# A change to a kernel

A Trainium2 kernel in raw Bass. Each change is traced through the code before it is run; then its result is given, and at the end why.

## The inputs

From the reference program:

~~~python
D_MODEL = 1024
BATCH = 1
SEQ = 256
DEPTH = 2
HEAD_DIM = 64
BRANCH_WIDTH = D_MODEL
N_BRANCH = 3
SSM_INNER = BRANCH_WIDTH
SSM_HEAD_DIM = 64
SSM_HEADS = SSM_INNER // SSM_HEAD_DIM
SSM_GROUPS = 4
SSM_HEADS_PER_GROUP = SSM_HEADS // SSM_GROUPS
SSM_STATE = 128
SSM_CONV_DIM = SSM_INNER + 2 * SSM_GROUPS * SSM_STATE
CONV_WIDTH = 4
SSD_CHUNK = 128
SWA_HEADS = BRANCH_WIDTH // HEAD_DIM
SWA_KV_HEADS = 4
SWA_GROUP = SWA_HEADS // SWA_KV_HEADS
SWA_WINDOW = 128
SWA_BLOCK = 128
FOX_HEADS = BRANCH_WIDTH // HEAD_DIM
FOX_BLOCK = 128
ROPE_THETA = 10000.0
NORM_EPS = 1e-6
IN_SIZES = (SSM_CONV_DIM, SSM_INNER, SSM_HEADS,
            SWA_HEADS * HEAD_DIM, SWA_KV_HEADS * HEAD_DIM, SWA_KV_HEADS * HEAD_DIM, BRANCH_WIDTH,
            FOX_HEADS * HEAD_DIM, FOX_HEADS * HEAD_DIM, FOX_HEADS * HEAD_DIM, FOX_HEADS, BRANCH_WIDTH,
            N_BRANCH * D_MODEL)
N_IN = sum(IN_SIZES)
DEPTH_2 = 1
MEM_LEN = 256
SSM_WIDTH = 512
SSM_GROUP = 16
SSM_STATE_2 = 64
def setup_inputs(seed=0):
    out = dict(first_inputs(seed))
    for name, value in second_inputs(seed + 1).items():
        if name != "x":
            out[name + "_2"] = value
    return out
def setup_inputs(seed=0):
    import zlib
    import numpy as np
    out = dict(_drawn_inputs(seed))
    spreads = {}
    factors = {'sinks': 3.731,
     'g_mem_2': 8.0,
     'lam_re_2': 64.0,
     'log_dt_2': 173.504,
     'c_im_2': 28.816,
     'g_q_2': 26.126,
     'g_k_2': 35.378,
     'g_qm_2': 6.594,
     'g_km_2': 7.961,
     'b_group_2': 52.976,
     'b_expert_2': 36.951,
     'lam_im_2': 8.0,
     'b_re_2': 8.0,
     'b_im_2': 8.0,
     'c_re_2': 8.0,
     'w_glu_2': 4.385,
     'g_ffn_2': 6.909}
    for name, (base, spread) in spreads.items():
        noise = np.random.default_rng([zlib.crc32(name.encode()), seed]).standard_normal(out[name].shape)
        drawn = base * np.exp(spread * noise) if base else spread * noise
        out[name] = __import__('jax').numpy.asarray(drawn.astype(out[name].dtype))
    for name, factor in factors.items():
        out[name] = (out[name] * factor).astype(out[name].dtype)
    return out
~~~

## The kernel

This version passes the check below. Parts that the changes do not touch are left out, as marked.

~~~python
from contextlib import ExitStack
from dataclasses import dataclass
import itertools
import numpy as np
import concourse.bass as bass
from concourse import mybir
F32 = mybir.dt.float32
F32R = mybir.dt.float32r
BF16 = mybir.dt.bfloat16
I32 = mybir.dt.int32
ALU = mybir.AluOpType
ACT = mybir.ActivationFunctionType
AX = mybir.AxisListType.X
ADD, SUB, MUL, MAX, MIN = ALU.add, ALU.subtract, ALU.mult, ALU.max, ALU.min
P = 128
D = 1024
S = 256
T = S // P
KD = D // P
# ... lines 20 to 23 left out
LATER, STRUCK = 1e37, -1e38
LAYERS = 2
AHEAD = 3
PK = 2
CH = 512
# ... lines 29 to 34 left out
HEADS, HD = 16, 64
# ... lines 36 to 41 left out
ST = SG * SN // P
TOPK = min(256, S // 4)
EXP, FF = 32, 512
# ... lines 45 to 52 left out
ROWS = [rows_for(r, skip) for r, skip in zip(BLOCK_RANK, BLOCK_SKIP)]
WAYS = [P // n for n in ROWS]
LOAD = [RANKS.index(r) for r in BLOCK_RANK]
SLOTS = 2 * S
SLOT_QUARTERS = SLOTS // 256
LAST_START = [SLOTS - n for n in ROWS]
SKIP = 1048576.0
MAMBA = [2, 2, 2, 2, 1] * 2 + [1, 3, 1, 1, 1] + [1] * 9 + [1, 1, 1]
WINDOW = [3, 1, 3, 1, 1, 1] + [1] * 18 + [1]
FORGET = [1, 1] + [1] * 18 + [1]
# ... lines 63 to 71 stand in the diff
    for _ in range(head):
        next(main)
    for share in shares:
        next(side)
# ... lines 76 to 81 left out
def run(steps):
    for _ in steps:
        pass
def braid(main, **sides):
    for side, pieces in BRAID:
# ... lines 87 to 99 left out
    def __call__(self, sem, by=1):
        self.n[sem.name] = self.n.get(sem.name, 0) + by
        return self.n[sem.name]
class Own:
    def __init__(self, engine, sem):
        self.engine, self.sem, self.n = engine, sem, {}
        self.last = None
    def did(self, inst, sem=None, value=None):
        sem = self.sem if sem is None else sem
        if value is None:
            value = self.n.get(sem.name, 0) + 1
        self.n[sem.name] = value
        inst.then_inc(sem, 1)
        self.last = (sem, value)
    def prev(self):
        sem, value = self.last
        self.engine.wait_ge(sem, value)
class Banks:
    def __init__(self, slots):
        self.slots, self.at = slots, 0
    def turn(self):
        self.at += 1
        return self.slots[(self.at - 1) % len(self.slots)]
# ... lines 123 to 155 left out
def build(nc, d, out):
    ctx = ExitStack()
    with ctx:
        starts = {}
        def sb(name, cols, dt=F32):
            starts[name] = -(-nc.sbuf_base // 32) * 32
            return ctx.enter_context(nc.sbuf_tensor(name, [P, cols], dt))
        def over_tile(name, cols, tile, skip=0, dt=F32R):
            return nc.alloc_sbuf_tensor_at(name, [P, cols], dt, offset=starts[tile] + 4 * skip)
        def sem(name):
            return ctx.enter_context(nc.semaphore(name))
# ... lines 167 to 176 left out
        full = [sem(f"full{i}") for i in range(8)]
        drained = [sem(f"drained{i}") for i in range(8)]
# ... lines 179 to 185 left out
        y_a_ready, rope_ready, lf_ready, merged_ready, rot_ready, sel_ready, y_dsa_done, heads_ready, v_ready, states_ready, gelu_ready, y_ssm_done = (
            sem(n) for n in ("y_a_ready", "rope_ready", "lf_ready", "merged_ready", "rot_ready", "sel_ready", "y_dsa_done", "heads_ready",
                             "v_ready", "states_ready", "gelu_ready", "y_ssm_done"))
# ... lines 189 to 195 stand in the diff
        router_ready, gained_made, token_factor, in_counting = (sem(n) for n in ("router_ready", "gained_made", "token_factor", "in_counting"))
        order_in, order_ready, in_blocks, silu_made, hid_done = (sem(n) for n in ("order_in", "order_ready", "in_blocks", "hidden_silu", "hid_done"))
        last_in, rows_cleared, ends_summed = (sem(n) for n in ("last_in", "rows_cleared", "ends_summed"))
# ... lines 199 to 205 left out
        merged = sb("merged", T * D)
        R = [sb(f"r{i}", T * D) for i in range(11)]
# ... lines 208 to 213 left out
        scratch = [sb(f"scratch{i}", CH) for i in range(4)]
# ... lines 215 to 217 left out
        pos_f = sb("positions", T + S)
        rows2 = sb("rows2", 64 * 2 + 128 * 2 + NGRP + EXP)
        selmask = sb("selected_mask", T * S, BF16)
        bank_all = ctx.enter_context(nc.psum_tensor("bank", [P, 8 * CH], F32))
# ... lines 222 to 234 left out
        h_flat, y_flat = (over_tile(n + "_all", KD * S, n + "_hi", 0, F32) for n in ("h", "y"))
        h_all, y_all = by_k(h_flat[:, :], KD), by_k(y_flat[:, :], KD)
        spare = [over_tile(f"spare{i}", T * D, f"w_hi{i}", 0, F32) for i in range(4)] + [over_tile(f"spare_{n}", T * D, n, 0, F32) for n in ("h_lo", "y_lo")]
# ... lines 238 to 283 left out
        def cols_of(tag, w, c0, n, dst3, dcol, kind="plain", scale=None, lhs=hT, whole=False):
            got = []
# ... lines 286 to 290 left out
        def mix_of(tag, y3, n_k, wg, wp, bias, first, lhs=None, **ready):
# ... lines 292 to 295 left out
            got = []
# ... lines 297 to 302 left out
        def out_of(tag, w, ready, whole=False, scale=None):
            yk = yT
            sp = split(tag, m3, yk, KD, ready)
            sp.by_columns = True
            sp.scale = scale
            return [Chunk((tag, i), yk, w[:, n0:n0 + CH], KD, CH, "residual", split=sp if i == 0 else None, needs=sp, whole=whole, three=whole,
                          dst=lambda t, n0=n0: x3[:, t, n0:n0 + CH]) for i, n0 in enumerate(range(0, D, CH))]
# ... lines 310 to 320 left out
        state = R[10][:, 0:D]
# ... lines 322 to 335 left out
        gates_half = [over_tile(f"gates_{n}", LAYERS * G, "merged", (i + 1) * P)[:, :] for i, n in enumerate(("hi", "lo"))]
# ... lines 337 to 359 left out
        kmv = tok(R[4][:, :])
# ... lines 361 to 364 left out
        qT_m, kT_m = by_k(R[8][:, 0:D], 4), by_k(R[8][:, D:2 * D], 4)
# ... lines 366 to 371 stand in the diff
        gained = tok(R[0][:, :])
        QUARTERS = [(half, t) for half in range(2) for t in range(T)]
        e2 = {}
        e2["kmv"] = cols_of("kmv", d["w_mem_kv"], 0, 2 * CH, kmv, 0, lhs=mem_pair)
        for c in e2["kmv"]:
# ... lines 377 to 384 left out
        def mix2(i, tag, y3, wup, lhs=None, first=False, **ready):
# ... lines 386 to 389 left out
            products = [Chunk(((tag, 2), "branch", n), yk, d[wup][:, n * CH:(n + 1) * CH], 4, CH, "branch", first=first, whole=True,
                              split=sp if n == 0 else None, needs=sp, dst=lambda t, n=n: m3[:, t, n * CH:(n + 1) * CH], gate=lambda t, n=n: place(n, t)) for n in range(2)]
            return gates, products
        u2, q2, kvi2, qm2 = (cols_of(n, w2, c0, c, dst, o, **of_h) for n, c0, c, dst, o in
                             (("u2", U2, CH, u3, 0), ("q2", Q2, CH, qk, 0), ("kvi", KVI2, QM2 - KVI2, qk, CH), ("qm", QM2, CH, qm3, 0)))
        (gates_d, products_d), (gates_m, products_m) = mix2(1, "dsa", y_dsa, "w_up_dsa", first=True, heads="dsa"), mix2(2, "mem", y_m, "w_up_mem", heads="mem")
# ... lines 396 to 403 stand in the diff
                pieces.append((c.src.rearrange("p (k n) -> p k n", k=KD), c.n, KD))
# ... lines 405 to 409 left out
        for l in range(LAYERS):
            for stage in ("first", "mamba", "window", "forget", "last"):
# ... lines 412 to 418 stand in the diff
                if c.three:
# ... lines 420 to 424 left out
        def step_of(x, kind, j):
            if kind == "down":
# ... lines 427 to 433 stand in the diff
        for x in range(BLOCKS):
# ... lines 435 to 438 left out
        xs = by_k(over_tile("xs", KD * SLOTS, "r4", 0, F32)[:, :], KD)
# ... lines 440 to 448 left out
        last_by_token = scratch[1][:, :].rearrange("p (w t d s) -> p w t d s", w=2, t=T, d=2)
# ... lines 450 to 456 stand in the diff
        slots = over_tile("slots", T * SLOTS, "scratch0")[:, :].rearrange("p (t s) -> p t s", t=T)
# ... lines 458 to 465 left out
        both = chosen_bf[:, :].rearrange("p (c e) -> p c e", c=2)
# ... lines 467 to 470 left out
        start_f, before, beyond = (bias_rows[1][:, 248 + 38 * i:248 + 38 * i + BLOCKS] for i in range(3))
# ... lines 472 to 492 left out
        acc, used_at, last_pv = {}, {}, {}
# ... lines 494 to 503 left out
        def tensor_program(e):
            nx = Awaited()
            bulk, bulk2, ssm_banks, work, mixed = Banks([0, 1, 2, 3]), Banks([0, 1]), Banks([2, 3]), Banks([4, 5, 6]), Banks([7])
            score_banks, turn_bank = Banks([4, 5]), Banks([6])
            n_piece, n_used, n_bias = [0], [0], [0]
            def take(ring, key):
                b = ring.turn()
                uses[b] += 1
                if uses[b] > 1:
                    e.wait_ge(drained[b], uses[b] - 1)
                acc[key] = (b, uses[b])
                return b, banks[b]
            def await_drained(key):
                b, n = acc[key]
                e.wait_ge(drained[b], n)
# ... lines 519 to 565 left out
            def dense(chunks):
                for c in chunks:
# ... lines 568 to 581 left out
                    if c.whole:
                        mine = []
                        for i in range(T * c.n_k // PK):
# ... lines 585 to 599 left out
                            if k0 + PK == c.n_k:
                                done.then_inc(full[b], 1)
# ... lines 602 to 607 left out
                    got = [take(bulk, (c.name, t)) for t in range(T)]
# ... lines 609 to 615 left out
                    for k0 in range(0, c.n_k, c.pk):
# ... lines 617 to 622 left out
                        for t, (b, bank) in enumerate(got):
# ... lines 624 to 627 left out
                            if ends:
                                done.then_inc(full[b], 1)
                        if ends:
                            used_at[n] = (full[got[1][0]], acc[(c.name, 1)][1])
# ... lines 632 to 645 stand in the diff
                        for j in range(2):
                            last[j].then_inc(full[got[j][0]], 1)
                    if 1 <= i <= len(units):
                        t, h0 = units[i - 1]
                        n = 2 * keys_of(t) // P
                        for j in range(2):
                            await_drained(("sc", tag, i - 1, j))
                        p = p_buf[(i - 1) % 2]
                        b, bank = take(turn_bank, ("pt", tag, i - 1))
                        for j in range(n):
                            done = e.transpose(bank[:, j * P:(j + 1) * P], p[:, j * P:(j + 1) * P], ident)
                        done.then_inc(full[b], 1)
                    if i >= 2:
                        t, h0 = units[i - 2]
                        kb = keys_of(t) // P
                        await_drained(("pt", tag, i - 2))
                        pT = pT_buf[i % 2]
                        for j in range(2):
                            h = h0 + j
                            g = (t, h // per_bank)
                            if g not in filled:
                                filled[g] = 0
                                take(mixed, ("pv", tag) + g)
                                last_pv[tag] = g
                            b, n = acc[("pv", tag) + g]
                            c = (h % per_bank) * dv
                            for kk in range(kb):
                                done = e.matmul(banks[b][:, c:c + dv], pT[:, (j * kb + kk) * P:(j * kb + kk + 1) * P], v_of(h, kk),
                                                start=(kk == 0), stop=(kk == kb - 1))
                            filled[g] += 1
                            if filled[g] == per_bank:
                                done.then_inc(full[b], 1)
                    yield
            def mamba(l):
                for half in range(2):
                    await_drained((((f"xbc{half}", l), 1), 1))
                    transposes(("raw", l, half), blocks_of(xbc[half], KD))
                    if half == 0:
# ... lines 684 to 687 left out
                        done.then_inc(full[b], 1)
# ... lines 689 to 737 left out
            def window(l):
# ... lines 739 to 747 left out
                def products(h, t, dst, alone):
                    keys, par = (t + 1) * P, HD * (h % 2)
# ... lines 750 to 756 left out
            def forget(l):
# ... lines 758 to 772 left out
                def products(h, t, dst, alone):
                    keys, par = (t + 1) * P, HD * (h % 2)
# ... lines 775 to 789 left out
            def first(l):
# ... lines 791 to 813 left out
            def sparse():
# ... lines 815 to 819 left out
                for t in range(T):
                    for par in range(2):
# ... lines 822 to 825 left out
                        done.then_inc(full[b], 1)
                    yield
                e.wait_ge(sel_ready, T)
                def products(h, t, dst, alone):
                    par = 64 * (h % 2)
# ... lines 831 to 835 left out
            def memory():
# ... lines 837 to 839 left out
                transposes(("kTm",), blocks_of(kmv[:, :, 0:CH], 4))
                yield
                await_drained(("kTm", 1))
# ... lines 843 to 849 stand in the diff
                await_drained(("uT", 1))
                def inputs(u):
                    k, j2 = divmod(u, 2)
                    e.wait_ge(in_b[k % 2], 32 * (k // 2 + 1))
                    for w in range(2):
                        b, bank = take(ssm_banks, ("bu", k, j2, w))
                        for j in range(2):
                            done = e.matmul(bank[:, j * S:(j + 1) * S], quarter_mats(k)[w][:, 2 * j2 + j, :], uT[:, k, :], start=True, stop=True)
                        done.then_inc(full[b], 1)
                def outputs(k):
                    e.wait_ge(states_ready, k + 1)
# ... lines 861 to 866 left out
                    done.then_inc(full[b], 1)
# ... lines 868 to 880 left out
                for k in range(0, 4, 2):
# ... lines 882 to 885 left out
                    done.then_inc(full[b], 1)
                yield
            def turn_quarter(q):
                half, t = QUARTERS[q]
                await_drained((("out2", half), t))
# ... lines 891 to 912 left out
            def moe():
# ... lines 914 to 984 left out
                for i in range(4):
                    await_drained(("xs", 0, i))
                for x in range(BLOCKS):
# ... lines 988 to 998 left out
                    if x == 3:
# ... lines 1000 to 1005 left out
                        done.then_inc(full[b], 1)
                turn_hidden(BLOCKS - 1)
                await_drained(("last",))
# ... lines 1009 to 1020 left out
                for t in range(T):
                    for n in range(2):
                        weighted(1, t, n, banks[acc[("end", t, n)][0]]).then_inc(ends_summed, 1)
            for l in range(LAYERS):
# ... lines 1025 to 1030 left out
                if l < LAYERS - 1:
                    weave(dense(L[l]["last"]), next_norm(l + 1), n_pieces(L[l]["last"]), NEXT)
                else:
                    weave(dense(L[l]["last"]), prepare(), n_pieces(L[l]["last"]), PREPARE)
            e.wait_ge(mem_lo, 4)
            run(dense(e2["kmv"]))
# ... lines 1037 to 1044 stand in the diff
        def vector_program(v):
            nx = Awaited()
            o = Own(v, own_dve)
            n_silu = [0]
            def await_full(key):
                b, n = acc[key]
                v.wait_ge(full[b], n)
                return b, n, banks[b]
            def await_drained(key):
                b, n = acc[key]
                v.wait_ge(drained[b], n)
            def tt(out_, a, b, op, sem=None, value=None):
                o.did(v.tensor_tensor(out_, a, b, op), sem, value)
            def ts(out_, a, s1, s2, op0, op1=None, sem=None, value=None):
                o.did(v.tensor_scalar(out_, a, s1, s2, op0) if op1 is None else v.tensor_scalar(out_, a, s1, s2, op0, op1), sem, value)
            def stt(out_, a, s1, b, op0, op1, sem=None, value=None):
                o.did(v.scalar_tensor_tensor(out_, a, s1, b, op0, op1), sem, value)
# ... lines 1062 to 1085 left out
            def split_half(s, half):
                for j in range(T):
# ... lines 1088 to 1091 left out
                    tt(by_k(scratch[2 + j][:, :], 4), by_k(bank[:, :], 4), bc(small_cols[:, s.col0 + 4 * half:s.col0 + 4 * half + 4], P), MUL, drained[b], n)
# ... lines 1093 to 1178 left out
            def dense(chunks):
                for c in chunks:
                    if c.split is not None:
                        do_split(c.split)
                    for k0 in range(0, c.n_k, c.pk):
                        feed(n_piece[0] + AHEAD)
                        n_piece[0] += 1
                        if c.whole and 2 * (k0 + c.pk) == c.n_k:
                            evict(c, [0])
                        if k0 + c.pk == c.n_k:
                            evict(c, [1] if c.whole else range(T))
                        yield
# ... lines 1191 to 1327 left out
            def attention(tag, units, heads, dv, keys_of, y3, stats_of, sink=None, gated=False):
                mx_all, sum_all = stats_of
                per_bank = min(CH // dv, heads)
                filled = {}
                for i in range(len(units) + 2):
                    if i < len(units):
                        t, h0 = units[i]
                        for j in range(2):
# ... lines 1336 to 1342 stand in the diff
                            tt(mx, mx, sink[:, h0:h0 + 2], MAX)
                            o.prev()
                        ts(mx, mx, -1.0, None, MUL, sem=max_made)
                    if i >= 2:
                        t, h0 = units[i - 2]
                        for j in range(2):
                            g = (t, (h0 + j) // per_bank)
                            filled[g] = filled.get(g, 0) + 1
                            if filled[g] == per_bank:
                                first = g[1] * per_bank
                                finish(tag, g, t, first, i - 2, heads, dv, per_bank, y3, mx_all, sum_all, sink, gated)
                    yield
            def finish(tag, g, t, h0, unit, heads, dv, nh, y3, mx_all, sum_all, sink, gated):
# ... lines 1356 to 1364 left out
                else:
                    for j in range(2):
                        await_drained(("sc", tag, unit, j))
# ... lines 1368 to 1374 left out
                if gated:
# ... lines 1376 to 1378 left out
                    tt(dst, dst, bank[:, 0:nh * dv], MUL, drained[b], n)
                else:
                    b, n, bank = await_full(("pv", tag) + g)
                    tt(d3, bank[:, 0:nh * dv].rearrange("p (h c) -> p h c", h=nh), bc(sm, dv), MUL, drained[b], n)
# ... lines 1383 to 1476 left out
            def turns():
                first = by_k(R[8][:, 0:512], 2 * ST)
# ... lines 1479 to 1488 left out
                tt(first[:, ST:2 * ST, :], steps, bc(thn, 16), MUL)
                o.prev()
                tt(first[:, 0:ST, :], steps, bc(tht, 16), MUL)
                o.prev()
                ts(whole, first, ROUND, None, ADD)
                o.prev()
# ... lines 1495 to 1500 stand in the diff
                    part = slice(4 * i, 4 * i + 4)
                    tt(turn[:, i * D:(i + 1) * D].rearrange("p (s a b) -> p s a b", s=4, a=16), a16[:, part, :].unsqueeze(3).to_broadcast([P, 4, 16, 16]),
                       b1[:, part, :].unsqueeze(2).to_broadcast([P, 4, 16, 16]), ADD)
                o.prev()
# ... lines 1505 to 1515 stand in the diff
                await_drained((("q2", 0), 1))
                await_drained((("kvi", 0), 1))
                def heads(x3_, n):
                    return x3_[:, :, 0:HD * n].rearrange("p t (h c) -> p t h c", c=HD)
                ss, r, tmp = head_stats
                x9 = heads(qk, 9)
# ... lines 1522 to 1546 left out
                o.did(v.tensor_copy(rot[:, :, 576:640], rot[:, :, 512:576]))
                o.did(v.tensor_copy(rot[:, :, 960:1024], rot[:, :, 896:960]), rot_ready)
# ... lines 1549 to 1584 stand in the diff
                yield from attention("dsa", UNITS_DSA, 8, HD, lambda t: S, y_dsa, att["dsa"])
            def memory():
                ts(g_qm, g_qm, 128 ** -0.5, None, MUL)
                o.prev()
                await_drained((("kmv", 1), 1))
# ... lines 1590 to 1592 left out
                def heads(x3_):
# ... lines 1594 to 1611 left out
            def ssm():
# ... lines 1613 to 1616 left out
                def unit(u):
# ... lines 1618 to 1624 left out
                    (b0, n0, bank0), (b1, n1, bank1) = await_full(("bu", k, j2, 0)), await_full(("bu", k, j2, 1))
# ... lines 1626 to 1633 left out
                    tt(tm, bre, es, MUL, drained[b0], n0)
# ... lines 1635 to 1868 left out
            def moe():
# ... lines 1870 to 1884 left out
                for x in range(BLOCKS + 1):
# ... lines 1886 to 1898 left out
                    if x == 4:
                        b, n, bank = await_full(("last",))
# ... lines 1901 to 1913 left out
            def first(l):
# ... lines 1915 to 1947 left out
            for t in range(T):
                stt(x3[:, t, :], x3[:, t, :], r[:, t:t + 1], R[9][:, 0:D], MUL, MUL, scaled_made)
            feed(n_piece[0] + AHEAD + 2)
# ... lines 1951 to 1963 stand in the diff
        def scalar_program(a):
# ... lines 1965 to 1968 left out
            def await_full(key):
                b, n = acc[key]
                a.wait_ge(full[b], n)
                return b, banks[b]
            def await_drained(key):
                b, n = acc[key]
                a.wait_ge(drained[b], n)
            def feed(upto):
                while n_fed[0] <= min(upto, len(pieces) - 1):
# ... lines 1978 to 1986 left out
                    if n == first_late + 3:
                        b, k = acc[((("ssm", 2), "branch", 1), T - 1)]
                        a.wait_ge(full[b], k)
                    a.copy(halves(n)[0], raw_of(n)).then_inc(w_hi, 1)
            def rsqrt(r, x):
# ... lines 1992 to 1994 left out
                a.activation(r, r, ACT.Exp, scale=-0.5).then_inc(heads_guess, 1)
# ... lines 1996 to 2005 left out
            def split_half(s, half):
                for j in range(T):
                    await_drained(("split", s.tag, 2 * half + j))
                    a.copy(s.pair[0][:, 4 * half:4 * half + 4, j * P:(j + 1) * P], by_k(scratch[2 + j][:, :], 4)).then_inc(half_made, 1)
# ... lines 2010 to 2071 left out
            def dense(chunks):
                for c in chunks:
                    if c.split is not None:
                        do_split(c.split)
                    for k0 in range(0, c.n_k, c.pk):
                        feed(n_piece[0] + AHEAD)
                        n_piece[0] += 1
                        if c.whole and 2 * (k0 + c.pk) == c.n_k:
                            evict(c, [0])
                        if k0 + c.pk == c.n_k:
                            evict(c, [1] if c.whole else range(T))
                        yield
# ... lines 2084 to 2138 left out
            def attention(tag, units, heads, dv, keys_of, p_buf, pT_buf, stats_of, sink=False):
                mx_all, sum_all = stats_of
                per_bank = min(CH // dv, heads)
                filled = {}
                for i in range(len(units) + 2):
                    if i < len(units):
                        t, h0 = units[i]
                        keys, c = keys_of(t), t * heads + h0
                        a.wait_ge(max_made, nx(max_made))
                        for j in range(2):
                            b, bank = await_full(("sc", tag, i, j))
                            a.activation(p_buf[i % 2][:, j * keys:(j + 1) * keys], bank[:, 0:keys], ACT.Exp,
                                         bias=mx_all[:, c + j:c + j + 1], accum_out=sum_all[:, c + j:c + j + 1]).then_inc(drained[b], 1)
                    if 1 <= i <= len(units):
                        n = 2 * keys_of(units[i - 1][0])
                        b, bank = await_full(("pt", tag, i - 1))
                        a.copy(pT_buf[(i - 1) % 2][:, 0:n], bank[:, 0:n]).then_inc(drained[b], 1)
                    if i >= 2 and sink:
                        t, h0 = units[i - 2]
                        for j in range(2):
                            g = (t, (h0 + j) // per_bank)
                            filled[g] = filled.get(g, 0) + 1
                            if filled[g] == per_bank:
                                c = t * heads + g[1] * per_bank
                                a.wait_ge(sink_sum, nx(sink_sum))
                                a.activation(es_b[:, c:c + per_bank], es_b[:, c:c + per_bank], ACT.Exp).then_inc(sink_exp, 1)
                    yield
# ... lines 2166 to 2209 left out
            def table(half):
                sine, cosine = R[2 + half][:, :], R[half][:, :]
                a.wait_ge(turns_made, 2 * half + 2)
                a.activation(cosine, sine, ACT.Abs).then_inc(turned_abs, 1)
                a.wait_ge(turned_abs, half + 1)
                a.activation(cosine, cosine, ACT.Sin, bias=quarter_turn, scale=-2 * PI).then_inc(table_made, 1)
                a.activation(sine, sine, ACT.Sin, scale=2 * PI).then_inc(table_made, 1)
                yield
            def sparse():
                rsqrt(*head_stats[1::-1])
# ... lines 2220 to 2227 stand in the diff
                yield
                copy_blocks(("qTm",), qT_m, 4)
                copy_blocks(("kTm",), kT_m, 4)
                yield
                yield from attention("mem", UNITS_MEM, 4, 128, lambda t: S, p_9, pT_9, att["mem"])
            def ssm():
# ... lines 2234 to 2238 left out
                a.activation(g1, g1, ACT.Tanh, scale=0.5 * 2.0 * (2.0 / np.pi) ** 0.5).then_inc(gelu_tanh, 1)
                yield
                for k in (0, 2):
                    b, bank = await_full(("glu", k))
                    a.activation(g1[:, k * S:(k + 2) * S], bank[:, :], ACT.Tanh, scale=0.5).then_inc(drained[b], 1)
# ... lines 2244 to 2247 left out
            def fill(q, i):
                b, bank = await_full(("xs", q, i))
                a.copy(xs[:, 2 * i:2 * i + 2, q * 256:(q + 1) * 256], by_k(bank[:, :], 2)).then_inc(drained[b], 1)
# ... lines 2251 to 2273 left out
            def square_quarter(q):
                half, t = QUARTERS[q]
                await_drained((("out2", half), t))
# ... lines 2277 to 2311 left out
            def first(l):
# ... lines 2313 to 2326 left out
                if l == 0:
                    a.wait_ge(in_gates, 16 * LAYERS)
# ... lines 2329 to 2346 left out
            await_drained(((("out", LAYERS - 1), 1), 1))
# ... lines 2348 to 2353 left out
            run(dense(e2["kmv"]))
            run(table(0))
# ... lines 2356 to 2362 stand in the diff
        def pool_program(g):
# ... lines 2364 to 2370 left out
            def store_gates():
# ... lines 2372 to 2375 left out
                g.wait_ge(gates_stored, 48 * LAYERS)
# ... lines 2377 to 2385 left out
            def scale_quarter(k):
                c0, c1 = quarter_mats(k)[2:4]
# ... lines 2388 to 2393 stand in the diff
                g.tensor_tensor(c0, c0, f_r, MUL)
# ... lines 2395 to 2401 left out
            def braided():
                g.wait_ge(bias_used, sum(c.bias is not None for e in L for c in e["forget"] + e["last"]))
                for k in range(4):
                    scale_quarter(k)
            def store_rows(x):
# ... lines 2407 to 2412 left out
                g.indirect_dma_start(d["y_rows"].rearrange("r (w c) -> (r w) c", w=ways), bass.IndirectOffsetOnAxis(ap=row_i[:, x:x + 1], axis=0),
                                     y_out[x % 2][:, 0:D // ways], None, bounds_check=2 * S * ways - 1, oob_is_err=False).then_inc(scattered[x % 2], 16)
            def moe():
                norm_root()
                for x in range(last_blocks[0]):
# ... lines 2418 to 2426 stand in the diff
                    g.wait_ge(scattered[i], 16 * ((last_blocks[0] + 1 - i) // 2))
                for t in range(T):
                    for c in range(2):
                        g.indirect_dma_start(own_rows[t][c], None, d["y_rows"][:, :],
                                             bass.IndirectOffsetOnAxis(ap=position_i[:, c * T + t:c * T + t + 1], axis=0),
                                             bounds_check=SLOTS - 1, oob_is_err=False).then_inc(in_y[t], 16)
# ... lines 2433 to 2448 left out
        def sync_program(s):
# ... lines 2450 to 2459 left out
            def dense(chunks):
                for c in chunks:
                    for k0 in range(0, c.n_k, c.pk):
                        feed(n_piece[0] + AHEAD + 2)
                        n_piece[0] += 1
                        yield
            def load_rows(l):
# ... lines 2467 to 2470 left out
                s.dma_start(rows[:, 0:80], d["rows"][:, r0:r0 + 80].to_broadcast([P, 80])).then_inc(in_rows, 16)
# ... lines 2472 to 2488 left out
            def ssm():
                yield
                for u in range(8):
                    if u in (1, 3):
                        for w in range(2):
                            b, n = acc[("bu", u // 2, 1, w)]
                            s.wait_ge(full[b], n)
                        load_b(u // 2 + 2)
                    if u in (3, 5):
                        b, n = acc[("ys", (u - 3) // 2)]
                        s.wait_ge(full[b], n)
                        load_c((u - 3) // 2 + 2)
                    if u == 6:
                        s.wait_ge(states_ready, 2)
# ... lines 2503 to 2528 left out
            s.dma_start(rows2[:, :], d["rows"][:, r0:r0 + n_small].to_broadcast([P, n_small])).then_inc(in_rows2, 16)
            b, n = acc[("memT", 3)]
            s.wait_ge(full[b], n)
            s.dma_start(R[9][:, 0:D], d["rows"][:, ROWS2["final"]:ROWS2["final"] + D].to_broadcast([P, D])).then_inc(in_final, 16)
            run(dense(e2["kmv"]))
            for k in range(2):
                load_b(k)
# ... lines 2536 to 2542 stand in the diff
                wr = R[1][:, 0:KD * n_r].rearrange("p (k n) -> p k n", k=KD)
                s.dma_start(wr[:, :, 0:NGRP], d["w_group"].rearrange("(k p) n -> p k n", p=P)).then_inc(in_router, 16)
                s.dma_start(wr[:, :, NGRP:n_r], d["w_expert"].rearrange("(k p) n -> p k n", p=P)).then_inc(in_router, 16)
                s.dma_start(gain_row, d["rows"][:, ROWS2["ffn"]:ROWS2["ffn"] + D].to_broadcast([P, D])).then_inc(in_gain, 16)
# ... lines 2547 to 2551 left out
                s.wait_ge(full[b], n)
# ... lines 2553 to 2555 left out
            for i in range(EXP):
                x = LOAD.index(i)
                expert = s.value_load(expert_i[0:1, x:x + 1], min_val=0, max_val=EXP - 1)
                for n, kind in enumerate(("gate", "up", "down")):
                    source = d["w_" + kind][bass.DynSlice(expert, 1)].rearrange("e (p k) n -> p (e k n)", p=P)
                    for j in range(2):
# ... lines 2562 to 2567 stand in the diff
                    s.wait_ge(x_final, t * 2 + n + 1)
                    s.dma_start(out[t * P:(t + 1) * P, n * CH:(n + 1) * CH], x3[:, t, n * CH:(n + 1) * CH]).then_inc(stored, 16)
            s.wait_ge(stored, 32 * T)
def shape_constants():
    i = np.arange(P)
    c = np.zeros((P, 1280 + CH + 6 * BLOCKS), np.float32)
# ... lines 2574 to 2596 left out
    for j, table in enumerate((i[:, None] % np.array(ROWS), i[:, None] // np.array(ROWS), np.array(WAYS)[None, :])):
        c[:, 1280 + CH + (3 + j) * BLOCKS:1280 + CH + (4 + j) * BLOCKS] = table
    return c
def kernel(**inputs):
# ... lines 2601 to 2659 left out
    d["y_rows"] = nc.dram_tensor("y_rows", (2 * S, D), F32, kind="Internal").ap()
# ... lines 2661 to 2664 left out
~~~

## The check

Each version is built for the chip and then run in the instruction-level simulator with its race detector on. The run must end, and the outputs must be finite and agree with the reference within bounds. A version can fail by a data race, a semaphore race, a deadlock, NaN or inf, wrong values, a read of memory that it has not written, or a refusal by the build. The simulator fills memory that was never written with NaN and refuses most reads of bytes that still belong to an earlier tile. The race detector takes semaphore waits and drains, with what follows from them, as order. Queue order serves between TensorE's matmuls and transposes, except in the row-tile case below; on another engine it does not order a compute instruction's write after an earlier compute instruction's read, whatever the distance. It also counts as data races, when nothing orders them, two engines on one PSUM bank and 32-partition quadrant, reads included; two matmuls from different row tiles of one tiling mode into one bank and quadrant; and two Pool instructions in which different Q7 cores both read or both write the same 16 partitions, the cores being counted from each operand's start partition. A wait on an engine's compute instruction covers its earlier compute instructions. Most reads of SBUF or PSUM bytes last written under another tensor's name are refused, padding included.

## Change 1, to the kernel above

~~~diff
--- before.py
+++ after.py
@@ -63,9 +63,9 @@
 PREPARE = [3, 3, 6, 12]
 FIRST, NEXT = [1, 4, 4], [22, 2]
 BRIDGE = [6, 3, 2, 1]
-BRAID = [("S", 3), ("S", 3), ("S", 2), ("S", 0), ("C", 5), ("C", 0), ("S", 1), ("C", 4), ("C", 6), ("S", 1), ("C", 0), ("C", 1), ("C", 0),
+BRAID = [("S", 3), ("S", 3), ("S", 2), ("S", 0), ("C", 5), ("C", 0), ("S", 1), ("C", 0), ("C", 7), ("S", 1), ("C", 1), ("C", 1), ("C", 0),
          ("S", 2), ("C", 0), ("C", 1), ("M", 2), ("C", 0), ("C", 1), ("S", 2), ("C", 0), ("C", 1), ("C", 0), ("M", 1), ("S", 1),
-         ("M", 1), ("M", 1), ("M", 0), ("M", 1), ("S", 0), ("M", 0), ("M", 0), ("S", 0)]
+         ("M", 1), ("S", 0), ("M", 1), ("M", 1), ("M", 1), ("S", 0), ("M", 1), ("M", 0)]
 UNITS, UNITS_DSA, UNITS_MEM = ([(t, h) for t in range(T) for h in range(0, n, 2)] for n in (HEADS, 8, 4))
 def weave(main, side, n_main, shares, head=1):
     total, due, given = sum(shares), 0, head
@@ -189,7 +189,7 @@
         heads_var, heads_guess = sem("heads_var"), sem("heads_guess")
         turns_made, turned_abs, table_made = sem("turns_made"), sem("turned_abs"), sem("table_made")
         quarter_scaled, quarter_used, x_final = sem("quarter_scaled"), sem("quarter_used"), sem("x_final")
-        in_moe = [sem(f"in_moe{i}") for i in range(15)]
+        in_moe = [sem(f"in_moe{i}") for i in range(17)]
         m_used = sem("m_used")
         mem_hi, mem_lo = sem("mem_hi_made"), sem("mem_lo_made")
         in_gain, ht_hi_made, ht_lo_made, mask_ready, slots_ready = (sem(n) for n in ("in_gain", "ht_hi_made", "ht_lo_made", "mask_ready", "slots_ready"))
@@ -366,6 +366,8 @@
         uT, ysT = by_k(spare[0][:, 0:D], 4), by_k(spare[0][:, D:2 * D], 4)
         v_at = [(spare[i][:, 0:D], spare[i][:, D:2 * D]) for i in (1, 2)]
         grown = [by_k(spare[3][:, i * D:(i + 1) * D], 4) for i in range(2)]
+        valid, later = ([y_flat[:, (2 * i + t) * S:(2 * i + t + 1) * S] for t in range(T)] for i in range(2))
+        weighed = [merged[:, t * D:(t + 1) * D] for t in range(T)]
         side_tmp, gelu_tmp = y_flat[:, D:2 * D], spare[1][:, 0:D]
         def quarter_mats(k):
             return [spare[5 - k % 2][:, j * CH:(j + 1) * CH].rearrange("p (i c) -> p i c", i=4) for j in range(4)]
@@ -396,8 +398,8 @@
         gates_s, products_s = mix2(0, "ssm", None, "w_up_ssm", lhs=(ysT,))
         e2["u"] = u2
         e2["side"] = q2 + kvi2 + qm2 + gates_s + gates_d + gates_m + products_d
-        e2["memory"] = products_m
-        e2["last"] = products_s + out_of("out2", d["w_out_2"], (merged_ready, 8 * LAYERS + 8), whole=True, scale=0.5)
+        e2["state"] = products_s
+        e2["last"] = products_m + out_of("out2", d["w_out_2"], (merged_ready, 8 * LAYERS + 8), whole=True, scale=0.5)
         pieces = []
         def add_pieces(c):
             if c.pk == KD:
@@ -412,7 +414,7 @@
                 for c in L[l][stage]:
                     add_pieces(c)
         in_halves = list(range(len(pieces)))
-        for stage in ("kmv", "u", "side", "memory", "last"):
+        for stage in ("kmv", "u", "side", "state", "last"):
             for c in e2[stage]:
                 at_piece = len(pieces)
                 add_pieces(c)
@@ -427,7 +429,7 @@
                 return first_step(x + 1) + (4 if x + 1 < BLOCKS else 0) + j
             return first_step(x) + 2 * ("gate", "up").index(kind) + j
         PLACES = ([R[i][:, :] for i in range(7, 11)] + [spare[i][:, :] for i in (1, 2, 3, 5, 4)] + [w_raw[:, i * 2 * D:(i + 1) * 2 * D] for i in range(3)]
-                  + [spare[0][:, :], y_flat[:, :], h_flat[:, :]])
+                  + [spare[0][:, :], y_flat[:, :], h_flat[:, :], R[6][:, :], R[3][:, :]])
         def load_of(x, kind, j):
             return 6 * LOAD[x] + 2 * ("gate", "up", "down").index(kind) + j
         last_use = {}
@@ -450,7 +452,9 @@
         of_last, of_second = (scratch[3][:, i * P:(i + 1) * P].rearrange("p (t s) -> p t s", t=T) for i in range(2))
         last_mask = scratch[3][:, 2 * P:3 * P].rearrange("p (w s) -> p w s", w=2)
         last_weights = scratch[0][:, :].rearrange("p (w t s) -> p w t s", w=2, t=T)
-        own_rows = [[R[i][:, 0:D], R[i][:, D:2 * D]] for i in (3, 6)]
+        last_scattered = 6 * (EXP - 2)
+        own_rows = [[PLACES[q % len(PLACES)][:, 0:D], PLACES[q % len(PLACES)][:, D:2 * D]] for q in (last_scattered - 2, last_scattered - 1)]
+        zeros = scratch[3][:, 3 * P:4 * P]
         def by_parts(x, bank):
             return bank.rearrange("p (k h s) -> p k s h", k=4, h=WAYS[x])
         y_out = [merged[:, i * D:(i + 1) * D] for i in range(2)]
@@ -632,14 +636,14 @@
                         else:
                             used(n, done)
                         yield
-            def attention(tag, units, heads, dv, keys_of, products, rest, v_of, p_buf, pT_buf):
+            def attention(tag, units, heads, dv, keys_of, products, rest, v_of, p_buf, pT_buf, ring=score_banks):
                 per_bank = min(CH // dv, heads)
                 filled = {}
                 for i in range(len(units) + 2):
                     if i < len(units):
                         t, h0 = units[i]
                         keys = keys_of(t)
-                        got = [take(score_banks, ("sc", tag, i, j)) for j in range(2)]
+                        got = [take(ring, ("sc", tag, i, j)) for j in range(2)]
                         last = [products(h0 + j, t, got[j][1][:, 0:keys], not rest) for j in range(2)]
                         for added in rest:
                             last = [added(h0 + j, t, got[j][1][:, 0:keys]) for j in range(2)]
@@ -843,7 +847,7 @@
                 def products(h, t, dst, alone):
                     return e.matmul(dst, qT_m[:, h, t * P:(t + 1) * P], kT_m[:, h, :], start=True, stop=alone)
                 yield from attention("mem", UNITS_MEM, 4, 128, lambda t: S, products, (), lambda h, b: kmv[:, b, CH + h * 128:CH + (h + 1) * 128],
-                                     [R[9][:, 0:CH], R[9][:, CH:2 * CH]], [R[9][:, 2 * CH:3 * CH], R[9][:, 3 * CH:4 * CH]])
+                                     [R[9][:, 0:CH], R[9][:, CH:2 * CH]], [R[9][:, 2 * CH:3 * CH], R[9][:, 3 * CH:4 * CH]], Banks([4, 5, 2, 3]))
             def ssm():
                 await_drained((("u2", 0), 1))
                 transposes(("uT",), blocks_of(u3, 4))
@@ -1037,8 +1041,8 @@
             norm_split(e2["h"])
             run(dense(e2["u"]))
             braid(dense(e2["side"]), S=ssm(), C=sparse(), M=memory())
-            run(dense(e2["memory"]))
             e.wait_ge(y_ssm_done, 1)
+            run(dense(e2["state"]))
             weave(dense(e2["last"]), bridge(), n_pieces(e2["last"]), BRIDGE)
             moe()
         @block.vector
@@ -1336,7 +1340,8 @@
                             await_full(("sc", tag, i, j))
                         c = t * heads + h0
                         mx = mx_all[:, c:c + 2]
-                        two = bank_all[:, 4 * CH:6 * CH].rearrange("p (h k) -> p h k", h=2)
+                        b0 = acc["sc", tag, i, 0][0]
+                        two = bank_all[:, b0 * CH:(b0 + 2) * CH].rearrange("p (h k) -> p h k", h=2)
                         o.did(v.tensor_reduce(mx, two[:, :, 0:keys_of(t)], AX, MAX))
                         o.prev()
                         if sink is not None:
@@ -1495,6 +1500,9 @@
                 stt(first, whole, ROUND, first, SUB, SUB)
                 o.prev()
             def table(half):
+                table_sums(half)
+                table_turns(half)
+            def table_sums(half):
                 a16, b1 = (by_k(R[8][:, 0:512], 2 * ST)[:, i * ST + 8 * half:i * ST + 8 * half + 8, :] for i in range(2))
                 turn, whole = (R[i + half][:, :] for i in (2, 0))
                 for i in range(2):
@@ -1505,11 +1513,19 @@
                 for i in range(2):
                     ts(whole[:, i * D:(i + 1) * D], turn[:, i * D:(i + 1) * D], ROUND, None, ADD)
                 o.prev()
+            def table_turns(half):
+                turn, whole = (R[i + half][:, :] for i in (2, 0))
                 for i in range(2):
                     cols = slice(i * D, (i + 1) * D)
                     stt(turn[:, cols], whole[:, cols], ROUND, turn[:, cols], SUB, SUB, turns_made)
             def by_h(a, h):
                 return a.rearrange("p (h c) -> p h c", h=h)
+            def causal():
+                for t in range(T):
+                    ts(valid[t], pos_f[:, T:T + S], pos_f[:, t:t + 1], None, ALU.is_le)
+                o.prev()
+                for t in range(T):
+                    ts(later[t], valid[t], -1.0, LATER, ADD, MUL)
             def sparse():
                 v.wait_ge(in_rows2, 16)
                 ts(g_q, g_q, HD ** -0.5, None, MUL)
@@ -1549,36 +1565,24 @@
                 yield
                 yield
                 for t in range(T):
-                    isc, valid, tmp_i = R[9][:, 0:S], R[9][:, S:2 * S], R[9][:, 2 * S:3 * S]
+                    isc = R[9][:, 0:S]
                     wi, top = wi_all[:, 4 * t:4 * t + 4], top8[:, 8 * t:8 * t + 8]
                     ts(wi, qk[:, t, 960:964], 4 ** -0.5 * HD ** -0.5, None, MUL)
-                    o.prev()
-                    first = True
+                    so_far = later[t]
                     for par in range(2):
-                        b, n, bank = await_full(("isc", t, par))
+                        await_drained(("isc", t, par))
                         for j in range(2):
                             h = 2 * j + par
-                            ts(isc if first else tmp_i, bank[:, j * S:(j + 1) * S], 0.0, wi[:, h:h + 1], MAX, MUL, *((drained[b], n) if j else ()))
                             o.prev()
-                            if not first:
-                                tt(isc, isc, tmp_i, ADD)
-                                o.prev()
-                            first = False
-                    ts(valid, pos_f[:, T:T + S], pos_f[:, t:t + 1], None, ALU.is_le)
-                    o.prev()
-                    ts(tmp_i, valid, -1.0, LATER, ADD, MUL)
-                    tt(isc, isc, valid, MUL)
-                    o.prev()
-                    tt(isc, isc, tmp_i, ADD)
+                            stt(isc, weighed[t][:, h * S:(h + 1) * S], wi[:, h:h + 1], so_far, MUL, ADD)
+                            so_far = isc
                     o.prev()
                     for _ in range(TOPK // 8):
                         o.did(v.max(top, isc))
                         o.prev()
                         o.did(v.match_replace(isc, top, isc, STRUCK))
                         o.prev()
-                    ts(isc, isc, STRUCK, None, ALU.is_equal)
-                    o.prev()
-                    tt(isc, isc, valid, MUL)
+                    stt(isc, isc, STRUCK, valid[t], ALU.is_equal, MUL)
                     o.prev()
                     ts(selmask[:, t * S:(t + 1) * S], isc, -1.0, -NEG, ADD, MUL, sel_ready)
                     yield
@@ -1951,13 +1955,15 @@
             normalize(x3, normed2)
             feed(n_piece[0] + AHEAD + 4)
             turns()
-            table(0)
+            table_sums(0)
             run(dense(e2["kmv"]))
             do_split(e2["h"])
+            table_turns(0)
             table(1)
             run(dense(e2["u"]))
+            causal()
             braid(dense(e2["side"]), S=ssm(), C=sparse(), M=memory())
-            run(dense(e2["memory"]))
+            run(dense(e2["state"]))
             weave(dense(e2["last"]), bridge(), n_pieces(e2["last"]), BRIDGE)
             moe()
         @block.scalar
@@ -2220,8 +2226,11 @@
                 yield
                 copy_blocks(("aT",), aT, KD)
                 yield
-                yield
-                yield
+                for t in range(T):
+                    for par in range(2):
+                        b, bank = await_full(("isc", t, par))
+                        a.activation(weighed[t].rearrange("p (j u c) -> p u j c", j=2, u=2)[:, par], bank[:, :].rearrange("p (j c) -> p j c", j=2), ACT.Relu).then_inc(drained[b], 1)
+                    yield
                 yield from attention("dsa", UNITS_DSA, 8, HD, lambda t: S, p_9, pT_9, att["dsa"])
             def memory():
                 rsqrt(*mem_stats[1::-1])
@@ -2356,7 +2365,7 @@
             do_split(e2["h"])
             weave(dense(e2["u"]), table(1), n_pieces(e2["u"]), [2], 2)
             braid(dense(e2["side"]), S=ssm(), C=sparse(), M=memory())
-            run(dense(e2["memory"]))
+            run(dense(e2["state"]))
             weave(dense(e2["last"]), bridge(), n_pieces(e2["last"]), BRIDGE)
             moe()
         @block.gpsimd
@@ -2388,6 +2397,8 @@
                 tmc = [r[:, :].rearrange("p (i c) -> p i c", i=4) for r in bias_rows]
                 f_r, f_i = (bc(x[:, 4 * k:4 * k + 4], P) for x in (fr5, fi5))
                 g.wait_ge(in_c[k % 2], 32 * (k // 2 + 1))
+                if k == 2:
+                    g.wait_ge(states_ready, 3)
                 g.tensor_tensor(tmc[0], c0, f_i, MUL)
                 o.did(g.tensor_tensor(tmc[1], c1, f_i, MUL))
                 o.prev()
@@ -2418,9 +2429,9 @@
                     store_rows(x)
                     if x == 0:
                         g.wait_ge(scattered[0], 16)
-                        o.did(g.memset(own_rows[0][0][0:P // 2, :], 0.0))
+                        o.did(g.memset(zeros, 0.0))
                         o.prev()
-                        g.dma_start(d["y_rows"][LAST_START[-1]:SLOTS, :], own_rows[0][0][0:P // 2, :]).then_inc(rows_cleared, 16)
+                        g.dma_start(d["y_rows"][LAST_START[-1]:SLOTS, :].rearrange("r (a f c) -> (r a) f c", a=2, f=4), zeros.unsqueeze(1).to_broadcast([P, 4, P])).then_inc(rows_cleared, 16)
                         g.wait_ge(rows_cleared, 16)
                 g.wait_ge(own_rows_ready, 1)
                 for i in range(2):
@@ -2536,7 +2547,7 @@
                 load_c(k)
             run(dense(e2["u"]))
             braid(dense(e2["side"]), S=ssm(), C=idle(14), M=idle(8))
-            run(dense(e2["memory"]))
+            run(dense(e2["state"]))
             def bridge():
                 s.wait_ge(states_ready, 4)
                 n_r = NGRP + EXP
@@ -2562,6 +2573,9 @@
                         q = 6 * i + 2 * n + j
                         if q >= len(PLACES):
                             s.wait_ge(m_used, last_use[q - len(PLACES)] + 1)
+                        if q == len(PLACES) - 1:
+                            b, k = acc[("xs", SLOT_QUARTERS - 1, 3)]
+                            s.wait_ge(full[b], k)
                         s.dma_start(PLACES[q % len(PLACES)], source[:, j * 2 * D:(j + 1) * 2 * D]).then_inc(in_moe[q % len(PLACES)], 16)
             for t in range(T):
                 for n in range(2):
~~~

### Trace

1. The hunks in order.
 - BRAID is re-spaced.
 - `in_moe` goes from 15 to 17 semaphores.
 - New views `valid`, `later` (y_flat 0:1024) and `weighed` (merged).
 - products_s forms stage "state"; products_m moves into "last".
 - PLACES gains R[6] and R[3]. own_rows become PLACES[q%17] for q=178 and 179. `zeros` sits in scratch[3].
 - Tensor attention takes a `ring`; memory uses banks 4,5,2,3.
 - Tensor: `y_ssm_done` is awaited before "state".
 - Vector: the max reads from b0.
 - Vector: `table` is split into sums and turns, and `causal` is new.
 - Vector: the index score is rewritten.
 - Vector: table_turns(0) moves behind do_split(h).
 - Scalar: Relu of isc into weighed, plus the stage rename.
 - Pool: a states_ready wait for k=2, and the zero source of the clear.
 - Sync: a guard on q==16, plus the rename.

2. BRAID counts. Old pieces are 26+11+3=40 and new are 24+11+5=40. S steps number 11, C 14 and M 8 in both, matching `idle(14)` and `idle(8)`. The products_d pieces (37 to 40) come after the fourteenth C step. The counts hold.

3. Does the relocated score keep its value? Old: sum of relu·wi, times valid, plus (valid−1)·1e37. New: `so_far = later[t]`, then four stt of weighed·wi + so_far. For a valid key later is 0 and the order h=0,2,1,3 is kept. For an invalid key −1e37 absorbs the small terms, which leaves −1e37, as before. The Relu output `[:, par]` of "p (j u c) -> p u j c" lands at column (2j+par)·256, which is `h * S`. Values agree.

4. Is `weighed` ordered? Scalar waits full(isc), writes, and increments drained once per bank. Vector waits `await_drained(("isc", t, par))` before its reads. The old vector drain is removed, so each use still gets one increment. The last layer's reads of merged precede scalar's await of the last "out" chunk. products_d, first to write merged afterwards, follows vector's `o.prev()` chain. No printed line puts another use there, though where `place(n, t)` points is left out.

5. `causal`: valid[0] and valid[1] are written, then `o.prev()`, then later[0] and later[1]. The first stt comes after further waits on own_dve, which cover them. side_tmp is y_flat D:2D, disjoint from 0:1024. Both SBUF inputs of each stt start at partition 0, so the operands are legal.

6. Memory ring: unit 0 takes 4,5; unit 1 takes 2,3; unit 2 takes 4,5; unit 3 takes 2,3. Vector's b0·CH:(b0+2)·CH fits each pair. take() waits `drained[b]` at `uses[b] - 1`, shared with ssm_banks, so mixing is counted. Could the two sides interlock? The tail is M,S,M,M,M,S,M,M. Scalar's glu evictions come in the step after the gelu tanh, and tensor's glu products are before its last yield. The alignment of the earlier ys uses is in lines left out, and nothing printed contradicts it.

7. MoE places: 178%17=8 is spare[4], and 179%17=9 is w_raw 0:2D. The next loads would be 195 and 196, beyond 191, so no later load overwrites them. Pool waits `own_rows_ready` and the scattered counts before gathering. R[6] and R[3] are loaded only after value_load of an expert index. R[3] also waits for the last xs bank; other uses of R[6] in that phase are left out.

8. The clear: 64 rows of 1024 become (r a)=128, f=4, c=128. Source [128,128] broadcasts to [128,4,128], and a source may repeat. Memset, `o.prev()`, then the DMA. Columns 3P:4P of scratch[3] lie outside last_mask (2P:3P) and the of_* views (0:2P).

9. Pool's `states_ready` 3 for k=2: vector makes that state from the bu products, while scaled c serves the outputs. outputs(2) itself waits `states_ready, k + 1` = 3. No cycle.

10. The moved table_turns(0). Vector now runs table_sums(0), dense(kmv), do_split(e2["h"]), table_turns(0). Only `stt(..., turns_made)` in table_turns raises turns_made in the printed lines. Scalar's tail, with no lines missing between them, is `run(dense(e2["kmv"]))`, `run(table(0))`, `do_split(e2["h"])`. Scalar's table(0) opens with `a.wait_ge(turns_made, 2 * half + 2)`, that is ≥ 2. So scalar enters do_split(h) only after vector has left its own do_split(h). Formerly turns_made reached 2 ahead of vector's kmv, so this wait was harmless.

11. Can vector finish do_split(h) without scalar? Vector's split_half writes `scratch[2 + j]` with drained[b] for j=0,1, and half 1 reuses the same two tiles. Scalar's split_half awaits that drained and copies scratch[2+j] to `s.pair[0]` with half_made. Vector's half-1 writes to scratch[2] and scratch[3] must therefore follow scalar's half-0 copies, or the passing version would race. Drained alone is vector's own increment and cannot give that order. h is a normed split, with a gain column col0, the kind split_half handles. The exact wait (lines 1088 to 1091) and do_split's body are left out, but any such wait rests on an increment that scalar makes after table(0).

12. Trip: tensor transposes half 0; vector fills scratch[2] and scratch[3]; scalar stands at turns_made ≥ 2 with value 0. Vector at half 1 stands on half_made for the half-0 copies, which come behind scalar's table(0). Vector never reaches table_turns(0). Both stand for ever, and tensor then starves for h.

13. Stage order: products_s uses ysT without a split, and the wait on `y_ssm_done` now precedes it. Scalar's feed waits at first_late+3 for the ssm branch, which now ends four pieces earlier, so that wait only relaxes.

14. Weighing: the score, ring, places and clear close on printed lines or stay unshown. The cycle between turns_made and the half copies holds on every schedule if do_split(h) takes the split_half path, as the scratch reuse indicates. The forecast is a hang, with the unseen split lines as the remaining doubt.

Verdict before the run: it deadlocks (chance of passing: 36 in 100).

### Result

The version passed the check. It also gave the right result on a Trainium2 chip.

## Why change 1 passed

A near version failed with a data race:

~~~text
PsumBankConflict: PSUM bank conflict (core 0): DVE READ(bank) and the earlier PE WRITE(bank) both use PSUM bank 4, partitions 0-31, and nothing orders them: the earlier instruction is PE instruction #4980 and engine DVE is only synchronized with PE instructions through #4972.
Prior Instruction I-6337 :  PE Matmult out=[dt.float32@bank_set+2432:[[4096, 128], [1, 128]]] in=[dt.float32@consts_set:[[1280, 128], [1, 128]], dt.float32@r10_set+384:[[2048, 128], [1, 128]]] start_tensor_calc=True stop_tensor_calc=True is_transpose=True tile_size=(128, 128) tile_position=(0, 0)  update:S[full4]++1
[cut]
~~~

From that version to this one:

~~~diff
--- before.py
+++ after.py
@@ -1341,5 +1341,6 @@
                         c = t * heads + h0
                         mx = mx_all[:, c:c + 2]
-                        two = bank_all[:, 4 * CH:6 * CH].rearrange("p (h k) -> p h k", h=2)
+                        b0 = acc["sc", tag, i, 0][0]
+                        two = bank_all[:, b0 * CH:(b0 + 2) * CH].rearrange("p (h k) -> p h k", h=2)
                         o.did(v.tensor_reduce(mx, two[:, :, 0:keys_of(t)], AX, MAX))
                         o.prev()
~~~

The place that could most easily break is vector's score maximum. Memory now takes its pairs from `Banks([4, 5, 2, 3])`. `UNITS_MEM` has four units, so units 0 and 2 score into banks 4 and 5, and units 1 and 3 into banks 2 and 3. Vector waits for `await_full(("sc", tag, i, j))`, which follows the banks recorded in `acc`. The line `b0 = acc["sc", tag, i, 0][0]` makes the read follow the same record.

The near version kept `4 * CH:6 * CH`. For units 1 and 3 it would wait on banks 2 and 3 and read 4 and 5, and those waits do not cover a PE write there that comes after the scores. The message reports this kind of pair: a DVE read against PE transpose #4980 in bank 4, DVE being synchronized only through #4972. Its output offset 2432 is 4·512 + 384, so bank 4. The message names neither the tag nor the unit; memory's unit 1 or 3 is likely. The deciding rule is in the message and, as a hardware error, on the Trainium skill's PSUM page: two engines may not use one bank and quadrant unordered. In the kernel before the change the constant was safe, since every score pair came from `score_banks`, banks 4 and 5.

The trace in hindsight. Steps 11, 12 and 14 went wrong. The order in step 10 is right: scalar's table(0) waits for `turns_made`, so scalar enters its split of h after vector has left its own. Step 11 then assumed that `do_split(e2["h"])` takes `split_half` ("the kind split_half handles"), and step 12 built a certain cycle on that. The printed code gives neither that call nor a vector wait on `half_made` inside the split of h. Vector's printed sequence, split then `table_turns(0)`, closes a cycle only if that split waits, directly or through tensor, for something scalar does after table(0); none is shown, and no hang followed. The pass shows that vector's split of h can finish without scalar's. The trace flagged this doubt and still forecast the hang.

Step 6 did reach the real risk and closed it rightly, though briefly: it did not ask what a fixed bank slice would read for units 1 and 3. Step 13's "only relaxes" rests on `first_late`, whose definition it had not seen.

To carry over. When a helper is given a different ring of PSUM banks, check that every consumer on other engines takes its bank from the recorded allocation instead of a constant. When a producer is moved behind another call, call it a deadlock only if a printed wait closes the cycle.
